# A change to a kernel

A Trainium2 kernel in raw Bass. Each change is traced through the code before it is run; then its result is given, and at the end why.

## The inputs

From the reference program:

~~~python
D_MODEL = 1024
BATCH = 1
SEQ = 1024
DEPTH = 1
DEC_BATCH = 8
DEC_SEQ = 4
PAST_LEN = 2048
PAGE_SIZE = 128
A_HEADS = 8
A_HD = 64
A_W = A_HEADS * A_HD
A_LORA_W = 64
A_LORA_A = 64
A_LORA_G = 128
LNX_EPS = 64e-5
L2_EPS = 1e-24
B_GROUPS = 4
B_GW = 128
B_W = B_GROUPS * B_GW
POOL_WINDOWS = (2, 4, 8, 16)
POOL_BUF = 15
C_HEADS = 8
C_HD = 64
C_W = C_HEADS * C_HD
C_KV = 2
C_HPG = C_HEADS // C_KV
C_KVW = C_KV * C_HD
CMP_BLOCK = 64
N_SEL = 16
WINDOW = 512
Q_BLOCK = 128
FORCE_SCORE = 1e4
NEG = -1e30
N_BUCKETS = 32
MAX_DIST = 128
N_MEM = 256
M_HEADS = 4
M_HD = 128
M_W = M_HEADS * M_HD
D_FF = 4 * D_MODEL
RMS_EPS = 1e-6
OFF_R = 0
OFF_WL = OFF_R + A_W
OFF_K = OFF_WL + A_LORA_W
OFF_V = OFF_K + A_W
OFF_AL = OFF_V + A_W
OFF_GL = OFF_AL + A_LORA_A
A_COLS = OFF_GL + A_LORA_G
OFF_POOL = A_COLS
OFF_Q = OFF_POOL + B_W
OFF_KV = OFF_Q + C_W
OFF_CG = OFF_KV + 6 * C_KVW
OFF_MG = OFF_CG + 3 * C_HEADS
N_IN = OFF_MG + 3 * D_MODEL
~~~

The reference program's inputs, by name, type and shape:

~~~text
x_prompt: float32 [1, 1024, 1024]
x_sample: float32 [8, 4, 1024]
state_rwkv: float32 [1, 8, 8, 64, 64]
state_shift: float32 [1, 8, 1792]
state_pool: float32 [1, 8, 15, 512]
cache_cmp_k: float32 [1, 160, 128, 2, 64]
cache_cmp_v: float32 [1, 160, 128, 2, 64]
cache_slc_k: float32 [1, 160, 128, 2, 64]
cache_slc_v: float32 [1, 160, 128, 2, 64]
cache_win_k: float32 [1, 8, 512, 2, 64]
cache_win_v: float32 [1, 8, 512, 2, 64]
cache_mem_k: float32 [1, 8, 256, 4, 128]
cache_mem_v: float32 [1, 8, 256, 4, 128]
page_table: int32 [8, 16]
mem_prompt: float32 [1, 256, 1024]
rel_bias: float32 [32, 8]
norm_mix_g: float32 [1, 1024]
w_in: float32 [1, 1024, 6680]
shift_mu: float32 [1, 1792]
rwkv_w0: float32 [1, 512]
rwkv_w2: float32 [1, 64, 512]
rwkv_a0: float32 [1, 512]
rwkv_a2: float32 [1, 64, 512]
rwkv_g2: float32 [1, 128, 512]
rwkv_kk: float32 [1, 512]
rwkv_ka: float32 [1, 512]
rwkv_rk: float32 [1, 8, 64]
rwkv_lnx_g: float32 [1, 512]
rwkv_lnx_b: float32 [1, 512]
pool_w: float32 [1, 4, 128, 128]
pool_scale: float32 [1, 512]
nsa_q_g: float32 [1, 64]
nsa_k_g: float32 [1, 3, 64]
w_br_a: float32 [1, 512, 1024]
w_br_b: float32 [1, 512, 1024]
w_br_c: float32 [1, 512, 1024]
w_out: float32 [1, 1024, 1024]
norm_memx_g: float32 [1, 1024]
norm_mem_g: float32 [1, 1024]
w_mq: float32 [1, 1024, 512]
w_mk: float32 [1, 1024, 512]
w_mv: float32 [1, 1024, 512]
mem_q_g: float32 [1, 128]
mem_k_g: float32 [1, 128]
w_mo: float32 [1, 512, 1024]
norm_ffn_g: float32 [1, 1024]
w_ff1: float32 [1, 1024, 4096]
w_ff2: float32 [1, 4096, 1024]
~~~

## The kernel

This version passes the check below. Parts that the changes do not touch are left out, as marked.

~~~python
from contextlib import ExitStack
import numpy as np
import concourse.bass as bass
from concourse import mybir
class Shared:
    pass
F32 = mybir.dt.float32
I32 = mybir.dt.int32
F32R = mybir.dt.float32r
ALU = mybir.AluOpType
ACT = mybir.ActivationFunctionType
AX = mybir.AxisListType
P = 128
# ... lines 14 to 16 left out
DB, DT = 8, 4
TS = DB * DT
T = TP + TS
NC3 = 3
NW = T // NC3
TAIL = 15 + TS
T0 = T - TAIL
NTI = TP // P
# ... lines 25 to 36 left out
RMS_EPS = 1e-6
# ... lines 38 to 44 left out
B_R, B_K, B_V, B_WA, B_G, B_POOL, B_Q = 0, 4, 8, 12, 13, 14, 18
# ... lines 46 to 122 left out
def stage_front(nc, K, xh, xl, at, ahead, mem_rows, s_mem_rows):
    ctx = ExitStack()
    HALF = 4 * P
    with ctx:
        sb = lambda name, shape: ctx.enter_context(nc.sbuf_tensor(name, shape, F32))
# ... lines 128 to 134 left out
        s_prow, s_x = K.sem("param_rows_in"), K.sems("x_in", 3)
# ... lines 136 to 140 left out
        half = lambda i, z: K.ps[:, 2 * (i % 2) + z, :].rearrange("p (k n) -> p k n", k=4)[:, :, 0:ntok(i)]
# ... lines 142 to 231 left out
        def _(e):
# ... lines 233 to 243 left out
            def spread(z):
# ... lines 245 to 323 left out
def raw_slots(nc, K, ctx, tag, kb, nraw):
    R = Shared()
    R.kb, R.nraw, R.at = kb, nraw, nc.sbuf_base
    R.raw = ctx.enter_context(nc.sbuf_tensor(tag + "_raw", [P, nraw, kb, P], F32))
    R.s_in = K.sems(tag + "_weights_in", nraw)
    return R
def weight_slots(nc, K, ctx, tag, kb, nraw=NRAW, ahead=None):
# ... lines 331 to 378 left out
def stage_proj_a(nc, K, xs, order, xh, xl, moves, ahead, lora, M, s_mem_rows):
# ... lines 380 to 384 left out
    with ctx:
# ... lines 386 to 540 left out
        def _(e):
# ... lines 542 to 584 left out
            e.tensor_scalar(M.rstd[:, :], M.rstd[:, :], 1.0 / D, RMS_EPS, ALU.mult, ALU.add).then_inc(s_mvar, 1)
# ... lines 586 to 620 left out
def stage_rwkv_prep(nc, K, xs, ld, lora):
    KK, A, L = K.oA, K.oB, K.oC
    w2, spread, rb, oh = lora.w2, lora.spread, lora.rb, lora.oh
    ctx = ExitStack()
    with ctx:
        sq = ctx.enter_context(nc.sbuf_tensor("rw_sq", [P, 2, T], F32))
        rt = ctx.enter_context(nc.sbuf_tensor("rw_root", [32 * NC3, NW], F32))
# ... lines 628 to 630 left out
        s_bmm, s_bcp, s_bst = (K.sem("rw_bias_" + x) for x in ("spread", "copied", "stored"))
# ... lines 632 to 647 left out
        def _(e):
# ... lines 649 to 659 left out
            def to_channels(c):
                if c >= 2:
                    e.wait_ge(s_spu, c - 1)
                head_spread(e, K, spread, c, rt, 3 * (c % 2)).then_inc(s_sp, 1)
# ... lines 664 to 688 left out
        def _(e):
# ... lines 690 to 699 left out
            def relax(c):
                if c >= 2:
                    e.wait_ge(s_relu, c - 1)
                e.activation(inv[:, c % 2, :], A[:, c, :], ACT.Identity, scale=K.p("rwkv_ka", c), bias=K.par[:, NPAR + c:NPAR + c + 1]).then_inc(s_rel, 1)
            for c in range(4):
                if c >= 2:
                    e.wait_ge(s_ss, c - 1)
                e.activation(sq[:, c % 2, :], xs[:, B_K + c, :], ACT.Square, scale=K.p("rwkv_kk", c)).then_inc(s_sq, 1)
            e.wait_ge(s_mx, 1)
            e.activation(rt[:, :], rt[:, :], ACT.Sqrt).then_inc(s_rt, 1)
# ... lines 710 to 727 left out
        def _(e):
# ... lines 729 to 743 left out
            e.tensor_scalar(rt[:, :], K.ps[0:32 * NC3, 6, 0:NW], 64.0, 1e-24, ALU.mult, ALU.max).then_inc(s_mx, 1)
            e.wait_ge(s_rt, 1)
            e.reciprocal(rt[:, :], rt[:, :]).then_inc(s_inv, 1)
# ... lines 747 to 759 left out
def stage_rwkv_sample(nc, K, xs, ld, stP, stS, rows_in, rows_out):
# ... lines 761 to 764 left out
    with ctx:
        sb = lambda nm, sh: ctx.enter_context(nc.sbuf_tensor("sm_" + nm, sh, F32))
# ... lines 767 to 781 left out
        ps = K.ps
# ... lines 783 to 896 left out
        def _(e):
# ... lines 898 to 907 left out
            e.scalar_tensor_tensor(G[:, :, :, :].rearrange("p c z n -> p c (z n)"), four(4), 3e38,
                                   K.c("maskE").unsqueeze(1).to_broadcast([P, 4, 64]), ALU.min, ALU.mult).then_inc(s_gm, 1)
# ... lines 910 to 921 left out
            def spread(c):
                e.tensor_tensor(SVB[:, c, :, :], SV[:, c, :].unsqueeze(1).to_broadcast([P, DB, 64]),
                                K.c("batchE").unsqueeze(2).to_broadcast([P, DB, 64]), ALU.mult).then_inc(s_svb, 1)
            def update(c):
# ... lines 926 to 930 left out
                e.tensor_tensor(st, st, last.to_broadcast([P, 4, 2, 64]), ALU.mult).then_inc(s_up, 1)
# ... lines 932 to 941 left out
def stage_rwkv_prompt(nc, K, xs, ld, S0, rows_in):
# ... lines 943 to 948 left out
    with ctx:
        sb = lambda nm, sh: ctx.enter_context(nc.sbuf_tensor("rs_" + nm, sh, F32))
# ... lines 951 to 961 left out
        sem = lambda nm: K.sem("rs_" + nm)
# ... lines 963 to 966 left out
        s_he, s_te, s_ze, s_ue = (sem("early_" + x) for x in ("half", "half_copied", "step", "updated"))
        s_hl, s_tl, s_zl, s_ul = (sem("late_" + x) for x in ("half", "half_copied", "step", "updated"))
        s_rh, s_rhc, s_sa, s_sac = sem("rhs"), sem("rhs_copied"), sem("corrections"), sem("corrections_copied")
        s_st, s_stu, s_y, s_yc = sem("state_sum"), sem("state_updated"), sem("outputs"), sem("outputs_copied")
        ps = K.ps
# ... lines 972 to 988 left out
        def _(e):
# ... lines 990 to 1017 left out
            def half(c, l, bank, done):
# ... lines 1019 to 1122 left out
        def _(e):
# ... lines 1124 to 1148 left out
            def mask_scores(c, dst, s_in, s_out):
# ... lines 1150 to 1152 left out
                e.scalar_tensor_tensor(dst[:, c % 3, :, :, :].rearrange("p h z c -> p h (z c)"), ps[:, 3, :].rearrange("p (h c) -> p h c", h=4), 3e38,
                                       both("pairQ").to_broadcast([P, 4, 2 * n]), ALU.min, ALU.mult).then_inc(s_out, 1)
# ... lines 1155 to 1178 left out
            def update_state(c):
# ... lines 1180 to 1187 left out
                e.tensor_tensor(new[:, :, :], new[:, :, :], fac[:, :, c:c + 1].to_broadcast([P, 4, n]), ALU.mult).then_inc(s_stu, 1)
# ... lines 1189 to 1223 left out
        def _(e):
# ... lines 1225 to 1252 left out
            def copy_rhs(c):
# ... lines 1254 to 1256 left out
                e.activation(RH[:, :, :], quarter(4, 0), ACT.Copy, scale=-1.0).then_inc(s_rhc, 1)
# ... lines 1258 to 1286 left out
        def _(e):
            for c in range(NCH):
# ... lines 1289 to 1292 left out
                e.tensor_tensor(XT(c), MR[:, c % 3, :, 0, :], K.c("lvl0Q").unsqueeze(1).to_broadcast([P, 4, n]), ALU.mult).then_inc(s_mp, 1)
# ... lines 1294 to 1300 left out
def stage_rwkv_out(nc, K, xs, xs_at, moves, kv_raw):
    Y = K.oA
    ctx = ExitStack()
    with ctx:
        free_at = xs_at + 4 * B_WA * T
        g2 = nc.alloc_sbuf_tensor_at("ro_g2", [P, 512], F32, offset=free_at)
        spread = nc.alloc_sbuf_tensor_at("ro_to_channels", [32 * NC3, 4 * P], F32, offset=free_at + 2048)
        sq = ctx.enter_context(nc.sbuf_tensor("ro_sq", [P, 2, T], F32))
        rkk = ctx.enter_context(nc.sbuf_tensor("ro_rk", [P, 2, T], F32))
        rt = ctx.enter_context(nc.sbuf_tensor("ro_root", [32 * NC3, NW], F32))
# ... lines 1311 to 1315 left out
        c3 = lambda ap: ap.rearrange("p (c n) -> p c n", c=NC3)
# ... lines 1317 to 1325 left out
        def _(e):
# ... lines 1327 to 1333 left out
            e.activation(rt[:, :], rt[:, :], ACT.Sqrt).then_inc(s_rt, 1)
        @block.tensor
        def _(e):
# ... lines 1337 to 1359 left out
            for c in range(4):
                if c >= 1:
                    e.wait_ge(s_spu, 2 * c - 1)
                head_spread(e, K, spread, c, rt, 0).then_inc(s_sp, 1)
# ... lines 1364 to 1367 left out
        def _(e):
            for c in range(4):
                e.wait_ge(s_mean, c + 1)
                e.scalar_tensor_tensor(c3(Y[:, c, :]), bank(c % 2), -1.0 / 64, c3(Y[:, c, :]), ALU.mult, ALU.add).then_inc(s_cen, 1)
# ... lines 1372 to 1378 left out
            e.tensor_scalar(rt[:, :], K.ps[0:32 * NC3, 6, 0:NW], LNX_EPS, None, ALU.add).then_inc(s_ve, 1)
            for c in range(4):
                e.wait_ge(s_bon, c + 1)
                e.tensor_tensor(c3(xs[:, B_V + c, :]), c3(xs[:, B_V + c, :]), bank(1), ALU.mult).then_inc(s_bonu, 1)
                if c + 2 < 4:
                    bonus_terms(c + 2)
                if c == 0:
                    e.wait_ge(s_rt, 1)
                    e.reciprocal(rt[:, :], rt[:, :]).then_inc(s_inv, 1)
            for c in range(4):
                e.wait_ge(s_sp, c + 1)
                e.tensor_tensor(c3(Y[:, c, :]), c3(Y[:, c, :]), bank(0), ALU.mult).then_inc(s_spu, 1)
# ... lines 1391 to 1396 left out
                e.tensor_tensor(c3(Y[:, c, :]), c3(Y[:, c, :]), bank(1), ALU.mult).then_inc(s_spu, 1)
# ... lines 1398 to 1408 left out
def load_spread(e, K, spread, heads, sem):
    for n in range(NC3):
        e.dma_start(spread[32 * n:32 * n + 8, :], head_map(K, heads)).then_inc(sem, 16)
# ... lines 1412 to 1414 left out
        mm = e.matmul(K.ps[32 * n:32 * n + 32, bank, 0:NW], pick, sq[:, NW * n:NW * n + NW],
                      start=c == 0, stop=c == 3)
    return mm
def head_spread(e, K, spread, c, rt, bank):
    for n in range(NC3):
        mm = e.matmul(K.ps[:, bank + n, 0:NW], spread[32 * n:32 * n + 8, P * c:P * c + P], rt[32 * n:32 * n + 8, :],
                      start=True, stop=True)
    return mm
# ... lines 1423 to 1427 left out
def stage_kv(nc, K, kvt, xh, xl, near, cb, b31, idx, raw, wh1, wl1, ahead, order):
    HW = KVG // 2
    ctx = ExitStack()
    with ctx:
# ... lines 1432 to 1439 left out
        tile = lambda i: (P * i, 0) if i < NTI else (T - P, P - TS)
        @block.sync
        def _(e):
# ... lines 1443 to 1450 left out
            e.dma_start(K.d["s_state_pool"][0, :, 0:15 - DT, :], K.d["state_pool"][0, :, DT:15, :]).then_inc(K.out_sem("tail_stored"), 16)
        @block.gpsimd
        def _(e):
# ... lines 1454 to 1458 left out
            for h in range(8):
                e.dma_start(near[:, h, :], bass.AP(tensor=v, offset=h * BVL + REV - 2 * P + 1, ap=[[1, P], [1, 2 * P]])).then_inc(s_bt, 16)
                e.dma_start(cb[:, h, :], bass.AP(tensor=v, offset=h * BVL + REV + 63 - 64 * 14 - P + 1, ap=[[1, P], [64, 30]]),
# ... lines 1462 to 1502 left out
def stage_projections(nc, K, qT, EP, ES, kvt, xh, xl, ahead):
    ctx = ExitStack()
    with ctx:
        sb = lambda nm, sh: ctx.enter_context(nc.sbuf_tensor("pp_" + nm, sh, F32))
# ... lines 1507 to 1513 left out
        sem = lambda nm: K.sem("pp_" + nm)
        s_in, s_g, s_t, s_tc = sem("pool_in"), sem("kv_gain_in"), sem("state_turned"), sem("state_copied")
        s_v, s_r, s_k = sem("kv_mean"), sem("kv_rooted"), sem("kv_normed")
# ... lines 1517 to 1519 left out
        K.kv_stores = 6 + 4 + 2
        order = [B_POOL + g for g in range(4)] + [B_Q + c for c in range(4)]
# ... lines 1522 to 1525 left out
        def _(e):
# ... lines 1527 to 1533 left out
            for z, nm in enumerate(names):
                lo = NTI - 4 if z >= 4 else 0
                e.dma_start(pr("p_" + nm), kvt[:, lo:NTI, P * z:P * z + P]).then_inc(s_out, 16)
                if z < 4:
                    e.dma_start(K.d["s_" + nm][0].rearrange("b t g d -> (b t) (g d)"), kvt[0:TS, NTI, P * z:P * z + P]).then_inc(s_out, 16)
# ... lines 1539 to 1546 left out
        def _(e):
# ... lines 1548 to 1574 left out
            e.wait_ge(s_tc, 1)
# ... lines 1576 to 1582 left out
        def _(e):
            def take(m):
                e.wait_ge(W.s_mm, m + 1)
                b = banks(m)
                if m < 4:
# ... lines 1588 to 1590 left out
                    e.activation(K.utail[:, B_POOL + m, :], b[:, 2, NW - TAIL:NW], ACT.Copy)
                    e.drain().then_inc(s_ext, 1)
                else:
                    e.activation(qT[:, m - 4, :].rearrange("p (c n) -> p c n", c=NC3), b[:, :, 0:NW], ACT.Copy)
                e.drain().then_inc(s_raw, 1)
            def scaled(g):
                for n in range(NC3):
# ... lines 1598 to 1600 left out
                    if n < 2:
                        mm = e.activation(EP[:, g, 15 + NW * n:15 + NW * n + NW], o[:, 0:NW], ACT.Copy, scale=K.p("pool_scale", g))
                    else:
                        e.activation(EP[:, g, 15 + 2 * NW:LP], o[:, 0:LAST], ACT.Copy, scale=K.p("pool_scale", g))
                        mm = e.activation(ES[:, g, :, 15:], o[:, LAST:NW].rearrange("p (b t) -> p b t", t=DT), ACT.Copy, scale=K.p("pool_scale", g))
# ... lines 1606 to 1608 left out
            for z in range(2):
                e.wait_ge(s_v, z + 1)
                m, cnt = (P, 16) if z == 0 else (TS, 2)
                e.activation(ss[0:m, z, :, 0:cnt], ss[0:m, z, :, 0:cnt], ACT.Sqrt).then_inc(s_r, 1)
# ... lines 1613 to 1623 left out
            e.activation(kvt[0:TS, NTI, 768:KVG], kvt[0:TS, NTI, 768:KVG], ACT.Sigmoid)
            take(7)
        @block.vector
        def _(e):
            def key_norm(z, m, lo, hi):
# ... lines 1629 to 1635 left out
                e.tensor_scalar(ss[0:m, z, :, 0:2 * nt], ss[0:m, z, :, 0:2 * nt], 1.0 / 64, RMS_EPS, ALU.mult, ALU.add).then_inc(s_v, 1)
                e.wait_ge(s_r, z + 1)
                e.reciprocal(ss[0:m, z, :, 0:2 * nt], ss[0:m, z, :, 0:2 * nt])
                e.drain()
                for s in range(2):
                    kk = kvt[0:m, lo:hi, 256 + 256 * s:384 + 256 * s].rearrange("p i (g d) -> p i g d", g=2)
                    e.tensor_tensor(kk, kk, ss[0:m, z, s, 0:2 * nt].rearrange("p (i g) -> p i g", g=2).unsqueeze(3).to_broadcast([m, nt, 2, 64]), ALU.mult)
                    e.drain()
                    for i in range(lo, hi):
                        k2 = kvt[0:m, i, 256 + 256 * s:384 + 256 * s].rearrange("p (g d) -> p g d", g=2)
                        e.tensor_tensor(k2, k2, kg[0:m, s, :].unsqueeze(1).to_broadcast([m, 2, 64]), ALU.mult)
# ... lines 1647 to 1657 left out
                e.tensor_tensor(a[:, 15:31], a[:, 15:31], K.c("poolcnt")[:, 16 * g:16 * g + 16], ALU.mult)
                e.scalar_tensor_tensor(ES[:, g, :, 15:], s[:, :, 15:], inv, ES[:, g, :, 15:], ALU.mult, ALU.subtract)
                e.drain()
                e.tensor_tensor(EP[:, g, 15:31], a[:, 15:31], EP[:, g, 15:31], ALU.subtract)
                e.drain().then_inc(s_d, 1)
            low_block(e, W, 0)
            low_block(e, W, 1)
            e.memset(EP[:, :, 0:15], 0.0)
            e.wait_ge(s_g, 16)
            key_norm(0, P, 0, NTI)
            key_norm(1, TS, NTI, NTI + 1)
            e.drain().then_inc(s_k, 1)
            e.wait_ge(s_t, 1)
            for g in range(4):
                e.tensor_copy(ES[:, g, :, 0:15], K.ps[:, 7, 120 * g:120 * g + 120].rearrange("p (b t) -> p b t", t=15))
            e.drain().then_inc(s_tc, 1)
            low_block(e, W, 2)
            differences(0)
            low_block(e, W, 3)
            differences(1)
            low_block(e, W, 4)
            differences(2)
            low_block(e, W, 5)
            differences(3)
            low_block(e, W, 6)
            low_block(e, W, 7)
def stage_nsa_keys(nc, K, qT, kvt, kcd, vc, kh, kl, ksn, kwn, near, nearT, cb, b31, va, vbd, EP, ES, tail):
    scale = 0.125
    ctx = ExitStack()
    with ctx:
        sb = lambda nm, sh: ctx.enter_context(nc.sbuf_tensor("nk_" + nm, sh, F32))
        kc, sq, rt = sb("kc", [P, 16]), sb("sq", [P, 16]), sb("rt", [P, 16])
        qsq, qrt, spread = sb("q_sq", [P, 2, T]), sb("q_root", [32 * NC3, NW]), sb("q_to_channels", [32 * NC3, 4 * P])
        block = ctx.enter_context(nc.Block())
# ... lines 1692 to 1706 stand in the diff
            e.wait_ge(s_tc, 1)
            for b, at, c0, w in pieces:
                e.dma_start(K.d["p_state_shift"][0, :, c0:c0 + w], tail[14:15, b, at:at + w]).then_inc(s_tout, 16)
            for b, at, c0, w in pieces:
                e.dma_start(K.d["s_state_shift"][0, :, c0:c0 + w], tail[15 + DT - 1:TAIL:DT, b, at:at + w]).then_inc(s_tout, 16)
        @block.tensor
        def _(e):
            blk, ident = K.c("blk"), K.c("ident")
# ... lines 1715 to 1779 stand in the diff
                e.wait_ge(s_t, z + 1)
                cs = slice(512 * (z % 2), 512 * (z % 2) + 512)
                for g in range(2):
                    src = K.ps[64 * g:64 * g + 64, z, :]
# ... lines 1784 to 1792 stand in the diff
                e.activation(qsq[:, c % 2, :], qT[:, c, :], ACT.Square).then_inc(s_qs, 1)
            keys(0)
            keys(1)
            e.wait_ge(s_v, 1)
            e.activation(rt[:, :], rt[:, :], ACT.Sqrt).then_inc(s_r, 1)
            e.wait_ge(s_qv, 1)
            e.activation(qrt[:, :], qrt[:, :], ACT.Sqrt).then_inc(s_qr, 1)
            keys(2)
            keys(3)
# ... lines 1802 to 1807 stand in the diff
                          K.c("shiftrow")[64:128, :].unsqueeze(2).to_broadcast([64, 2, 2 * TP]))
# ... lines 1809 to 1853 stand in the diff
def gather(e, dst, cache, idx, b):
    rows = cache[0].rearrange("g (e s) h d -> (g e) (s h d)", s=SLOTS)
    return e.indirect_dma_start(dst, None, rows, bass.IndirectOffsetOnAxis(ap=idx[:, b:b + 1], axis=0))
def sample_homes(nc, low):
    M = Shared()
    at = lambda nm, off, sh: nc.alloc_sbuf_tensor_at("sa_" + nm, sh, F32, offset=off)
    M.bias = at("bias", low.x, [P, SROW])
    M.page = at("block_pages", low.x + 10400, [P, SLOTS * P])
    M.keys = at("keys_odd", low.x + 10400, [P, SLOTS * P])
    M.window = at("window_keys_odd", low.x + 18592, [P, 4, P])
    M.total = at("block_sums", low.x + 20640, [P, P])
    M.kc = at("block_keys", low.x + 22688, [P, DB, SCM])
    M.vcb = at("block_values_near", TOP - 4096, [SCM, DB, P])
    M.gates = at("prompt_gates", TOP - 4864, [P, NTI, 24])
    return M
def stage_nsa_prompt(nc, K, qT, kvt, kcd, va, vbd, kh, kl, near, nearT, cb, idx, sk, wk, M):
    units = [(i, g) for i in range(NTI) for g in range(2)]
    NU = len(units)
    KINDS = "sw"
    NPT = 4
    NB = 2 * DB
    cached = {u: [u - 4] if u < 12 else [2 * u - 16, 2 * u - 15] for u in range(4, NU)}
    def tiles(i):
        return [("s", j) for j in range(i + 1)] + [("w", j) for j in range(max(0, i - 4), i + 1)]
    def shade(i, kind, j):
        return "near" if j >= i - 1 else "edge" if kind == "w" and j == i - 4 else ""
    def looks(u):
        i, g = units[u]
        out = [("cmp", 0, [])] if g == 0 else []
        nn, far, w0 = min(2, i + 1), max(0, i - 1), max(0, i - 3)
        for a in range(4):
            out.append(("near", a, [("s", i + 1 - nn, nn), ("w", i + 1 - nn, nn)]))
            if far and i < 4:
# ... lines 1887 to 1925 left out
    with ctx:
        sb = lambda nm, sh, d=F32: ctx.enter_context(nc.sbuf_tensor("np_" + nm, sh, d))
# ... lines 1928 to 1944 left out
        def _(e):
            ident = K.c("ident")
            done = {"turn": 0, "shift": 0}
            def look(u, c):
# ... lines 1949 to 1956 left out
                if form == "cmp":
                    for h in range(8):
                        mm = e.matmul(o[:, 16 * h:16 * h + 16], QA[:, i % 2, h, :].bitcast(F32), kcd[:, h // 4, :], start=True, stop=True)
# ... lines 1960 to 2022 left out
            def final(u):
                i, g = units[u]
                e.wait_ge(s_scaled, u + 1)
                for b in range(2):
# ... lines 2027 to 2029 left out
                    mm = e.matmul(o, vbd[:, P * (2 * g + b):P * (2 * g + b) + P], cT[:, i % 2, :], start=False, stop=True)
# ... lines 2031 to 2056 left out
        def _(e):
            def queries_low(i):
                e.wait_ge(s_qh, 2 * i + 2)
                for pp in (0, 64):
                    src, at = qT[pp:pp + 64, :, P * i:P * i + P], QA[pp:pp + 64, i % 2, pp // 64::2, :]
                    mm = e.tensor_tensor(QA[64 - pp:128 - pp, i % 2, pp // 64::2, :], src, at.bitcast(F32), ALU.subtract)
                mm.then_inc(s_ql, 1)
            def see(u, c):
# ... lines 2065 to 2070 left out
                if form == "cmp":
                    e.tensor_tensor(sc[:, :, :], o[:, 0:P].rearrange("p (h j) -> p h j", h=8), cb[:, :, 14 - 2 * i:30 - 2 * i],
# ... lines 2073 to 2076 left out
                    e.tensor_tensor(sc[:, :, :], sc[:, :, :], cm[:, :].unsqueeze(2).to_broadcast([P, 8, 16]), ALU.subtract).then_inc(s_ca, 1)
                elif form == "cached":
                    if a % 2 == 0:
                        e.tensor_copy(M.kc[:, a // 2, :], o[:, 0:SCM]).then_inc(s_seen, 1)
# ... lines 2081 to 2091 left out
                else:
                    at = 0
                    for kind, j, n in pieces:
                        z, w = KINDS.index(kind), P * n
                        if form == "near":
                            mm = e.tensor_tensor_reduce(o[:, at:at + w], o[:, at:at + w], near[:, 4 * g + a, 2 * P - w:2 * P], 1.0, 3 * NEG,
# ... lines 2098 to 2103 left out
            def compressed(u):
# ... lines 2105 to 2108 left out
                e.tensor_tensor(sc[:, :, :], sc[:, :, :], K.c("cmask")[:, 14 - 2 * i:30 - 2 * i].unsqueeze(1).to_broadcast([P, 8, 16]), ALU.mult)
                e.reciprocal(cs[:, :], cs[:, :])
# ... lines 2111 to 2113 left out
                e.tensor_tensor(sc[:, :, :], sc[:, :, :], cs[:, :].unsqueeze(2).to_broadcast([P, 8, 16]), ALU.mult).then_inc(s_cp, 1)
# ... lines 2115 to 2119 left out
            def biased(G):
# ... lines 2121 to 2129 left out
                by = nearT[:, j - i + 1, 4 * g:4 * g + 4, :] if how == "near" else K.c("edgeT").unsqueeze(1).to_broadcast([P, 4, P])
                e.tensor_tensor(PT[:, G % NPT, :].rearrange("p (h n) -> p h n", h=4), K.ps[:, G % 2, :].rearrange("p (h n) -> p h n", h=4), by,
                                ALU.add).then_inc(s_add, 1)
            def scale(u):
# ... lines 2134 to 2136 left out
                e.reciprocal(co[:, :, :], got[:, :, :, 64])
# ... lines 2138 to 2142 left out
                e.tensor_tensor(O[:, :, :, :], got[:, :, :, 0:64], co[:, :, :].unsqueeze(3).to_broadcast([P, 2, 4, 64]),
                                ALU.mult).then_inc(s_scaled, 1)
            e.tensor_scalar(QB[64:128, :, :].rearrange("p b (h n) -> p (b h) n", n=P),
                            K.c("ident")[64:128, :].unsqueeze(1).to_broadcast([64, 8, P]), 0.0, None, ALU.mult).then_inc(s_clear, 1)
# ... lines 2147 to 2156 left out
            for u in range(NU):
# ... lines 2158 to 2161 left out
                for k in range(n):
# ... lines 2163 to 2173 left out
                    if k == at["turn"] and u >= 1:
                        scale(u - 1)
            scale(NU - 1)
        @block.scalar
        def _(e):
            def queries_high(i, pp):
                if i >= 2:
                    e.wait_ge(s_sc, gbase[2 * i - 2])
                e.activation(QA[pp:pp + 64, i % 2, pp // 64::2, :], qT[pp:pp + 64, :, P * i:P * i + P], ACT.Copy).then_inc(s_qh, 1)
# ... lines 2183 to 2288 left out
def stage_sample_attn(nc, K, kvt, qT, ksn, kwn, idx, sk, wk, low, M, moves, first):
# ... lines 2290 to 2294 left out
    bias, sk1, wk1, kc = M.bias, M.keys, M.window, M.kc
# ... lines 2296 to 2304 left out
    S = [at(f"scores{q}", low.tail + off, [P, SROW]) for q, off in enumerate((34976, 24576))]
    sq, rt = at("block_squares", low.x + 20640, [P, DB, SCM]), at("block_roots", low.x + 21664, [P, DB, SCM])
# ... lines 2307 to 2321 left out
    with nc.Block() as block:
        s_hz, s_g, s_r, s_qb = (K.sem("sa_" + x) for x in ("gates_by_head", "rows_stored", "rows_in", "queries_set"))
        s_k, s_wk = (K.sems("sa_" + x, DB) for x in ("keys_in", "window_in"))
        s_t, s_tc, s_s, s_n, s_ev = (K.sem("sa_" + x) for x in ("turned", "turned_copied", "scores", "new_scores", "scores_out"))
        s_near, s_sq, s_sm, s_v, s_r2, s_kc = (K.sem("sa_" + x) for x in (
# ... lines 2327 to 2369 left out
        def _(e):
# ... lines 2371 to 2377 left out
            e.dma_start(K.gscr[:, 0:768], kvt[0:TS, NTI, 0:768]).then_inc(s_g, 16)
# ... lines 2379 to 2387 left out
            for q in range(2):
                for t in range(DT):
                    e.dma_start(grow[t:P:DT, q, :], bass.AP(tensor=g, offset=KVG * (16 * q + t) + 768, ap=[[DT * KVG, 4], [3, 8], [1, 3]])).then_inc(s_r, 16)
            for z, c0 in enumerate((384, 640)):
                e.dma_start(vnew[0:DT, :, z, :], bass.AP(tensor=g, offset=c0, ap=[[KVG, DT], [DT * KVG, DB], [1, P]])).then_inc(s_r, 16)
# ... lines 2393 to 2398 left out
            e.wait_ge(s_s, NTURN)
# ... lines 2400 to 2411 left out
        def _(e):
            ident, blk = K.c("ident"), K.c("blk16")
            rows = lambda b: slice(32 * (b % 4), 32 * (b % 4) + 32)
            def turn(G):
# ... lines 2416 to 2420 left out
                if G >= 2:
                    e.wait_ge(s_tc, G - 1)
# ... lines 2423 to 2426 left out
            def score(G):
                b, z = order[G]
                e.wait_ge(s_tc, G + 1)
                if b == 4:
                    e.wait_ge(s_ev, 2 + z)
                e.matmul(K.ps[rows(b), z, :], Qbd[:, b, :], KT[:, G % RING, :], start=True, stop=True).then_inc(s_s, 1)
# ... lines 2433 to 2435 left out
            def new_scores(b):
# ... lines 2437 to 2443 left out
                e.matmul(K.ps[rows(b), 5, 16:16 + SCM], Qbd[:, b, :], kc[:, b, :], start=True, stop=True).then_inc(s_n, 1)
# ... lines 2445 to 2500 left out
            e.wait_ge(s_tc, NTURN)
# ... lines 2502 to 2504 left out
            e.wait_ge(s_r, 16 * (2 * DT + 2))
# ... lines 2506 to 2515 left out
        def _(e):
            def copy(G):
                e.wait_ge(s_t, G + 1)
                if G >= RING:
                    e.wait_ge(s_s, G - RING + 1)
                e.activation(KT[:, G % RING, :], K.ps[:, 6 + G % 2, :], ACT.Copy).then_inc(s_tc, 1)
            def root():
                e.wait_ge(s_v, 1)
                e.activation(rt[:, :, :], rt[:, :, :], ACT.Sqrt).then_inc(s_r2, 1)
# ... lines 2525 to 2557 left out
            e.wait_ge(s_s, NTURN)
# ... lines 2559 to 2564 left out
        def _(e):
            def block_keys():
                e.tensor_tensor(sq[:, :, :], kc[:, :, :], kc[:, :, :], ALU.mult).then_inc(s_sq, 1)
                e.wait_ge(s_sm, 1)
                e.tensor_scalar(rt[:, :, :].rearrange("p b j -> p (b j)"), K.ps[:, 5, 256:512], 1.0 / 64, RMS_EPS, ALU.mult, ALU.add).then_inc(s_v, 1)
# ... lines 2570 to 2572 left out
                e.scalar_tensor_tensor(kc[:, :, :], kc[:, :, :], K.p("kg_cmp", 0), rt[:, :, :], ALU.mult, ALU.mult).then_inc(s_kc, 1)
            def scores_out(q, z):
                e.wait_ge(s_s, 2 * NTG * (2 * q + 1) + 2 * z + 2)
# ... lines 2576 to 2638 left out
            def to_channels(q):
                e.wait_ge(s_ot, q + 1)
                t = K.ps[0:64, 0, 0:P].rearrange("p (b h t) -> p b h t", b=4, h=8)
                for h in range(8):
                    mm = e.tensor_copy(K.oC[64 * (h % 2):64 * (h % 2) + 64, h // 2, TP + 16 * q:TP + 16 * q + 16].rearrange("p (b t) -> p b t", t=DT),
                                       t[:, :, h, :])
                mm.then_inc(s_fin, 1)
            e.tensor_copy(gates[:, :].rearrange("p (h z) -> p h z", z=3),
                          kvt[0:TS, NTI, 768:KVG].rearrange("p (z h) -> p h z", z=3)).then_inc(s_hz, 1)
# ... lines 2648 to 2670 left out
            e.wait_ge(s_r, 16 * (2 * DT + 2))
# ... lines 2672 to 2677 left out
def stage_merge(nc, K, h, xh, xl, oh, lows, first, soon):
# ... lines 2679 to 2682 left out
    with ctx:
        sb = lambda nm, sh, dt=F32: ctx.enter_context(nc.sbuf_tensor("me_" + nm, sh, dt))
# ... lines 2685 to 2812 left out
def stage_merged_query(nc, K, w, wq, h, hh, hl, x, q, h_at, soon):
    slot_bytes = 2 * KD * P * 4
    raw, near = soon.raw, soon.near
# ... lines 2816 to 2819 left out
    with nc.Block() as block:
# ... lines 2821 to 2894 left out
        def _(e):
            def merged_high(c):
                e.activation(hh[:, :, chunk(c)], h[:, :, chunk(c)], ACT.Copy).then_inc(s_hh, 1)
# ... lines 2898 to 2913 left out
            def norm_high(c):
                e.wait_ge(s_nrm, c + 1)
                e.wait_ge(s_mm, count(c, KD - 1))
                e.activation(hh[:, :, chunk(c)], sq[:, :, :], ACT.Copy).then_inc(s_xh, 1)
            e.activation(hh[:, KD - 1, chunk(0)], h[:, KD - 1, chunk(0)], ACT.Copy).then_inc(s_hh, 1)
# ... lines 2919 to 2937 left out
        def _(e):
            def merged_low(c):
                e.wait_ge(s_hh, c + 1)
                e.tensor_tensor(hl[:, :, chunk(c)], h[:, :, chunk(c)], hh[:, :, chunk(c)].bitcast(F32), ALU.subtract).then_inc(s_hl, 1)
# ... lines 2942 to 2953 left out
            def variance(c):
                e.wait_ge(s_sum, c + 1)
                e.tensor_scalar(rstd[:, c % 2, :], K.ps[:, 4 + c % 2, 0:NW], 1.0 / D, RMS_EPS, ALU.mult, ALU.add).then_inc(s_var, 1)
# ... lines 2957 to 3015 left out
def stage_ffn(nc, K, xh, xl, xl32, x, ahead, at):
    GB = 4
    NG = 4 * D // P // GB
    RING = GB + 1
# ... lines 3020 to 3031 left out
    with ctx:
        W = ahead
        W.pre, W.s_mm = W.nraw, K.sem("ff_product")
        hh = ctx.enter_context(nc.sbuf_tensor("ff_hidden_high", [P, RING, T], F32R))
# ... lines 3036 to 3044 left out
        c3 = lambda ap: ap.rearrange("p (c n) -> p c n", c=NC3)
# ... lines 3046 to 3183 left out
def stage_mem(nc, K, q, x, w, xh, xl, xl32, h_at, ahead, first):
# ... lines 3185 to 3200 left out
    with nc.Block() as block:
        s_mk, s_mv, s_k, s_v, s_w = K.sem("mm_keys_in"), K.sem("mm_values_in"), K.sems("mm_s_keys_in", 2), K.sems("mm_s_values_in", 2), K.sems("mm_w_in", 2)
        s_qs, s_qc = K.sem("mm_q_rows_summed"), K.sem("mm_q_rows_copied")
        s_qsa, s_qsv, s_qn, s_qv, s_qr, s_rq, s_kg, s_z, s_q = (K.sem("mm_" + n) for n in (
            "q_squared_act", "q_squared_dve", "q_summed", "q_mean", "q_root", "q_rstd_set", "keys_gained", "s_queries_zero", "s_queries_set"))
        s_s, s_mx, s_ex, s_pr, s_pt, s_ptc, s_o, s_oh, s_ol = (K.sem("mm_" + n) for n in (
            "scores", "max", "exps", "probs", "probs_turned", "probs_copied", "values", "o_high_set", "o_low_set"))
        s_t, s_tc, s_ss, s_smx, s_sex, s_spr, s_spt, s_sptc, s_so, s_soc, s_sot, s_soh, s_sol = (K.sem("mm_s_" + n) for n in (
# ... lines 3209 to 3666 left out
def stage_store(nc, K, x):
    ctx = ExitStack()
    with ctx:
        rows = ctx.enter_context(nc.sbuf_tensor("so_rows", [P, 3, D], F32))
        block = ctx.enter_context(nc.Block())
        s_t, s_a, s_v = K.sem("so_turned"), K.sem("so_copied_act"), K.sem("so_copied_dve")
# ... lines 3673 to 3710 left out
def build(nc, aps):
    with ExitStack() as ctx:
        K = Shared()
        K.d = aps
        K.turn = {}
        K.n_prow = sum(2 if n in ("nsa_q_g", "kg_cmp") else 6 if n == "shift_mu" else 1 for n, _ in PARAMS)
        K.live = []
        def sem(name):
            K.live.append(nc.alloc_semaphore(name))
            return K.live[-1]
# ... lines 3721 to 3724 left out
        K.sem = sem
        stores = {n: nc.alloc_semaphore(n) for n in ("tail_stored", "kv_stored", "stPo_stored", "stSo_stored", "stSi_stored", "xn_again", "merge_w_in", "s_keys_near", "s_window_near", "s_keys_next", "s_window_next", "s_bias_in", "kv_w_in0", "kv_w_in1", "kv_rows_stored", "pool_rows_stored",
                                                      "mk_stored", "so_stored0", "so_stored1", "so_stored2")}
        K.out_sem = lambda name: stores[name]
        K.sems = lambda name, n: [K.sem(f"{name}{i}") for i in range(n)]
        K.c = lambda name: K.cst[:, CCOL[name][0]:CCOL[name][0] + CCOL[name][1]]
        K.p = lambda name, k: K.par[:, PCOL[name] + k:PCOL[name] + k + 1]
        sb = lambda name, shape: ctx.enter_context(nc.sbuf_tensor(name, shape, F32))
        K.ps = ctx.enter_context(nc.psum_tensor("ps", [P, 8, 512], F32))
        K.cst = sb("cst", [P, RESIDENT])
        K.par = sb("par", [P, NPAR + 4])
        low = Shared()
        utail_at = -(-nc.sbuf_base // 32) * 32
        K.utail = sb("utail", [P, B_Q, TAIL])
        K.shT = sb("shT", [P, NSHIFT, DB])
# ... lines 3740 to 3743 left out
        K.slab_at = slab
        K.oA, K.oB, K.oC = (on_slab(n, 4 * z, 4) for z, n in enumerate(("oA", "oB", "oC")))
        K.x_dram = nc.dram_tensor("x_channel_major", (P, KD * T), F32).ap()
        K.xh_dram = nc.dram_tensor("xn_high", (P, KD * T), F32R).ap()
        K.xl_dram = nc.dram_tensor("xn_low", (P, KD * T), F32R).ap()
        K.mkT_dram = nc.dram_tensor("mem_keys_turned", (P, 4 * 256), F32).ap()
        K.mv_dram = nc.dram_tensor("mem_values", (P, 2 * 512), F32).ap()
        K.bvec = nc.dram_tensor("bias_vectors", (8, BVL), F32).ap()
        K.gscr = nc.dram_tensor("sample_rows", (TS, KVG), F32).ap()
# ... lines 3753 to 3764 left out
        with nc.sbuf_tensor("xs", [P, NSHIFT, T], F32) as xs:
            xh, xl = on_slab("xn_h", 0, KD, F32R), on_slab("xn_l", KD, KD, F32R)
            ld = on_slab("ld", 12, 4)
            with ExitStack() as c0:
# ... lines 3769 to 3772 left out
                with nc.sbuf_tensor("xT", [P, KD, T], F32) as K.xT:
# ... lines 3774 to 3776 left out
                lora.w2, lora.spread, lora.rb, lora.oh = (c0.enter_context(nc.sbuf_tensor("rw_" + n, sh, F32)) for n, sh in (
# ... lines 3778 to 3783 left out
            with nc.sbuf_tensor("stP", [P, 4, 64], F32) as stP, nc.sbuf_tensor("state_rows_in", [P, 2, 8, 64], F32) as rows_near:
# ... lines 3785 to 3787 left out
                with nc.sbuf_tensor("stS", [P, 4, DB, 64], F32) as stS:
# ... lines 3789 to 3791 left out
        with ExitStack() as c1:
            s1 = lambda name, shape: c1.enter_context(nc.sbuf_tensor(name, shape, F32))
            kvt = s1("kvt", [P, NTI + 1, KVG])
            b31, ksn, kwn = s1("b31", [P, 8]), s1("ksn", [P, TS]), s1("kwn", [P, TS])
            qT = on_slab("qT", 12, 4)
            near_at = nc.sbuf_base
            near, cb = s1("near", [P, 8, 2 * P]), s1("cb", [P, 8, 30])
            idx = c1.enter_context(nc.sbuf_tensor("s_page_rows", [P, DB], mybir.dt.uint32))
            with ExitStack() as c2:
                sc = lambda name, shape: c2.enter_context(nc.sbuf_tensor(name, shape, F32))
# ... lines 3802 to 3807 left out
                tail = sc("tail_rows", [TAIL, B_Q, P])
                kcd, vc = sc("kcd", [P, 2, 16]), sc("vc", [16, P])
                kh, kl = (c2.enter_context(nc.sbuf_tensor(n, [P, 2, 2, TP], F32R)) for n in ("keys_high", "keys_low"))
                nearT, va, vbd = sc("near_turned", [P, 2, 8, P]), sc("values_ones", [P, 2, NTI, 2, 65]), sc("vc_by_head", [P, 512])
# ... lines 3812 to 3824 left out
        with nc.sbuf_tensor("h", [P, KD, T], F32) as h:
            hh, hl = on_slab("h_h", 0, KD, F32R), on_slab("h_l", KD, KD, F32R)
# ... lines 3827 to 3880 left out
~~~

## The check

Each version is built for the chip and then run in the instruction-level simulator with its race detector on. The run must end, and the outputs must be finite and agree with the reference within bounds. A version can fail by a data race, a semaphore race, a deadlock, NaN or inf, wrong values, a read of memory that it has not written, or a refusal by the build. The simulator fills memory that was never written with NaN and refuses most reads of bytes that still belong to an earlier tile. The race detector takes semaphore waits and drains, with what follows from them, as order. Queue order serves between TensorE's matmuls and transposes, except in the row-tile case below; on another engine it does not order a compute instruction's write after an earlier compute instruction's read, whatever the distance. It also counts as data races, when nothing orders them, two engines on one PSUM bank and 32-partition quadrant, reads included; two matmuls from different row tiles of one tiling mode into one bank and quadrant; and two Pool instructions in which different Q7 cores both read or both write the same 16 partitions, the cores being counted from each operand's start partition. A wait on an engine's compute instruction covers its earlier compute instructions. Most reads of SBUF or PSUM bytes last written under another tensor's name are refused, padding included.

## Change 1, to the kernel above

~~~diff
--- before.py
+++ after.py
@@ -1692,15 +1692,14 @@
         s_t, s_c, s_new, s_m, s_sq, s_s, s_v, s_r = (K.sem("nk_" + x) for x in (
             "turned", "copied", "new_turned", "means", "squared", "summed", "mean_sq", "rooted"))
         s_nr, s_l, s_nt, s_vc, s_vr = (K.sem("nk_" + x) for x in ("near_shifted", "keys_low", "near_turned", "vc_copied", "vc_spread"))
-        s_fl, s_fc, s_vb, s_nc, s_ntc = (K.sem("nk_" + x) for x in (
-            "biases_flipped", "biases_copied", "vc_by_head_set", "new_copied", "near_copied"))
+        s_fl, s_cbf, s_fc, s_vb, s_nc, s_ntc = (K.sem("nk_" + x) for x in (
+            "biases_flipped", "block_biases_flipped", "biases_copied", "vc_by_head_set", "new_copied", "near_copied"))
         s_map, s_qs, s_qm, s_qv, s_qr, s_qi, s_qp, s_qu = (K.sem("nk_q_" + x) for x in (
             "map_in", "squared", "summed", "mean", "rooted", "inverted", "spread", "spread_used"))
         s_tt, s_tc, s_tout, s_prow = K.sem("tail_turned"), K.sem("tail_copied"), K.out_sem("tail_stored"), K.out_sem("pool_rows_stored")
         pieces = [(b, at, c0, w) for b in range(NSHIFT) for at, (c0, w) in zip((0, 64), BLOCKS[b])]
         K.tail_stores = 2 * len(pieces) + 1
         c3 = lambda ap: ap.rearrange("p (c n) -> p c n", c=NC3)
-        qbank = lambda c: 4 if c % 2 == 0 else 0
         @block.sync
         def _(e):
             load_spread(e, K, spread, "H", s_map)
@@ -1715,65 +1714,72 @@
             def query_means(c):
                 e.wait_ge(s_qs, c + 1)
                 head_means(e, K, "H", c, qsq[:, c % 2, :], 7).then_inc(s_qm, 1)
-            for b in range(B_Q):
-                mm = e.transpose(K.ps[0:TAIL, b // 4, P * (b % 4):P * (b % 4) + P], K.utail[:, b, :], ident)
-            mm.then_inc(s_tt, 1)
-            e.matmul(K.ps[:, 6, 0:240], K.c("flip"), cb[:, :, :].rearrange("p h n -> p (h n)"), start=True, stop=True)
-            e.wait_ge(s_tc, 1)
+            def turn_near(b):
+                e.wait_ge(s_l, b + 1)
+                z, hh = b // 2, 4 * (b % 2)
+                for h in range(4):
+                    mm = e.transpose(K.ps[:, b, P * h:P * h + P], near[:, hh + h, P * z:P * z + P], ident)
+                mm.then_inc(s_nt, 1)
+            def to_channels(c):
+                if c >= 1:
+                    e.wait_ge(s_qu, c)
+                head_spread(e, K, spread, c, qrt, 4).then_inc(s_qp, 1)
             for a in range(4):
                 mm = e.matmul(K.ps[:, a, :], K.c("flip"), near[:, 2 * a:2 * a + 2, :].rearrange("p h n -> p (h n)"), start=True, stop=True)
             mm.then_inc(s_fl, 1)
+            query_means(0)
+            query_means(1)
+            e.matmul(K.ps[:, 6, 0:240], K.c("flip"), cb[:, :, :].rearrange("p h n -> p (h n)"), start=True, stop=True).then_inc(s_cbf, 1)
             for i in range(NTI):
                 e.matmul(K.ps[:, 4, 2 * i:2 * i + 2], kvt[:, i, 0:P], blk[:, 30:32], start=True, stop=True)
             for i in range(NTI):
                 mm = e.matmul(K.ps[0:16, 5, 0:P], blk[:, 30 - 2 * i:46 - 2 * i], kvt[:, i, P:2 * P], start=i == 0, stop=i == NTI - 1)
             mm.then_inc(s_m, 1)
-            query_means(0)
-            query_means(1)
-            e.wait_ge(s_fc, 1)
+            e.wait_ge(s_nr, 1)
             for z in range(4):
                 for i in range(4):
                     mm = e.transpose(K.ps[:, z, P * i:P * i + P], kvt[:, 4 * (z % 2) + i, 256 + 256 * (z // 2):384 + 256 * (z // 2)], ident)
                 mm.then_inc(s_t, 1)
             query_means(2)
             query_means(3)
+            e.wait_ge(s_fc, 1)
             e.transpose(K.ps[:, 6, 0:TS], kvt[0:TS, NTI, 256:384], ident[0:TS, 0:TS])
             e.transpose(K.ps[:, 6, TS:2 * TS], kvt[0:TS, NTI, 512:640], ident[0:TS, 0:TS]).then_inc(s_new, 1)
             e.wait_ge(s_sq, 1)
             e.matmul(K.ps[:, 4, 32:48], K.c("headsum"), sq[:, :], start=True, stop=True).then_inc(s_s, 1)
             e.wait_ge(s_vc, 1)
             e.matmul(K.ps[:, 5, 0:P], K.c("rep16")[0:16, :], vc[:, :], start=True, stop=True).then_inc(s_vr, 1)
-            e.wait_ge(s_nr, 1)
-            for b in range(4):
-                e.wait_ge(s_l, b + 1)
-                z, hh = b // 2, 4 * (b % 2)
-                for h in range(4):
-                    mm = e.transpose(K.ps[:, b, P * h:P * h + P], near[:, hh + h, P * z:P * z + P], ident)
-                mm.then_inc(s_nt, 1)
+            turn_near(0)
+            turn_near(1)
             e.wait_ge(s_map, 16 * NC3)
             e.wait_ge(s_qi, 1)
             e.wait_ge(s_v, 1)
             e.wait_ge(s_vb, 1)
             e.wait_ge(s_nc, 1)
-            for c in range(4):
-                if c == 1:
-                    e.wait_ge(s_ntc, 3)
-                if c >= 2:
-                    e.wait_ge(s_qu, c - 1)
-                head_spread(e, K, spread, c, qrt, qbank(c)).then_inc(s_qp, 1)
+            to_channels(0)
+            turn_near(2)
+            to_channels(1)
+            turn_near(3)
+            to_channels(2)
+            e.wait_ge(s_ntc, 4)
+            e.wait_ge(s_qv, 1)
+            for b in range(B_Q):
+                mm = e.transpose(K.ps[0:TAIL, b // 4 if b < 16 else 7, P * (b % 4):P * (b % 4) + P], K.utail[:, b, :], ident)
+            mm.then_inc(s_tt, 1)
+            to_channels(3)
         @block.gpsimd
         def _(e):
-            e.wait_ge(s_tc, 1)
-            e.dma_start(K.d["p_state_pool"][0, 0].rearrange("t (b n) -> t b n", n=P), tail[0:15, B_POOL:B_Q, :]).then_inc(s_prow, 16)
-            for b in range(DB):
-                e.dma_start(K.d["s_state_pool"][0, b, 15 - DT:15, :].rearrange("t (b n) -> t b n", n=P),
-                            tail[15 + DT * b:15 + DT * b + DT, B_POOL:B_Q, :]).then_inc(s_prow, 16)
             e.memset(va[:, :, :, :, 64:65], 1.0)
             for z in range(2):
                 e.tensor_copy(va[:, z, :, :, 0:64], kvt[:, 0:NTI, 384 + 256 * z:512 + 256 * z].rearrange("p i (g d) -> p i g d", g=2))
             for g in range(4):
                 e.tensor_copy(K.oB[:, g, 0:TP], EP[:, g, 15:])
                 e.tensor_copy(K.oB[:, g, TP:T].rearrange("p (b t) -> p b t", t=DT), ES[:, g, :, 15:])
+            e.wait_ge(s_tc, 1)
+            e.dma_start(K.d["p_state_pool"][0, 0].rearrange("t (b n) -> t b n", n=P), tail[0:15, B_POOL:B_Q, :]).then_inc(s_prow, 16)
+            for b in range(DB):
+                e.dma_start(K.d["s_state_pool"][0, b, 15 - DT:15, :].rearrange("t (b n) -> t b n", n=P),
+                            tail[15 + DT * b:15 + DT * b + DT, B_POOL:B_Q, :]).then_inc(s_prow, 16)
         @block.scalar
         def _(e):
             def keys(z):
@@ -1784,9 +1790,6 @@
                     e.activation(kh[0:64, z // 2, g, cs], src, ACT.Copy)
                     mm = e.activation(kh[64:128, z // 2, g, cs], src, ACT.Copy)
                 mm.then_inc(s_c, 1)
-            e.wait_ge(s_tt, 1)
-            e.activation(tail[:, :, :].rearrange("p b n -> p (b n)"),
-                         K.ps[0:TAIL, 0:5, :].rearrange("p a n -> p (a n)")[:, 0:B_Q * P], ACT.Copy).then_inc(s_tc, 1)
             for c in range(4):
                 if c >= 2:
                     e.wait_ge(s_qm, c - 1)
@@ -1802,6 +1805,9 @@
             for b in range(4):
                 e.wait_ge(s_nt, b + 1)
                 e.activation(nearT[:, b // 2, 4 * (b % 2):4 * (b % 2) + 4, :], K.ps[:, b, :].rearrange("p (h n) -> p h n", h=4), ACT.Copy).then_inc(s_ntc, 1)
+            e.wait_ge(s_tt, 1)
+            e.activation(tail[:, 0:16, :].rearrange("p b n -> p (b n)"), K.ps[0:TAIL, 0:4, :].rearrange("p a n -> p (a n)"), ACT.Copy)
+            e.activation(tail[:, 16:B_Q, :].rearrange("p b n -> p (b n)"), K.ps[0:TAIL, 7, 0:(B_Q - 16) * P], ACT.Copy).then_inc(s_tc, 1)
         @block.vector
         def _(e):
             e.tensor_copy(kl[64:128, :, :, :].rearrange("p z g n -> p z (g n)"),
@@ -1809,45 +1815,51 @@
             e.wait_ge(s_fl, 1)
             e.tensor_tensor(near[:, :, :].rearrange("p (a h) n -> p a h n", h=2), K.ps[:, 0:4, :].rearrange("p a (h n) -> p a h n", h=2),
                             b31[:, 0:8].rearrange("p (a h) -> p a h", h=2).unsqueeze(3).to_broadcast([P, 4, 2, 2 * P]), ALU.subtract).then_inc(s_nr, 1)
+            e.wait_ge(s_cbf, 1)
             e.tensor_copy(cb[:, :, :].rearrange("p h n -> p (h n)"), K.ps[:, 6, 0:240]).then_inc(s_fc, 1)
             e.wait_ge(s_m, 1)
             e.tensor_copy(kc[:, :], K.ps[:, 4, 0:16])
             e.tensor_copy(vc[:, :], K.ps[0:16, 5, 0:P]).then_inc(s_vc, 1)
             e.drain()
             e.tensor_tensor(sq[:, :], kc[:, :], kc[:, :], ALU.mult).then_inc(s_sq, 1)
-            e.wait_ge(s_qm, 4)
-            e.tensor_scalar(qrt[:, :], K.ps[0:32 * NC3, 7, 0:NW], 1.0 / scale ** 2, RMS_EPS / scale ** 2, ALU.mult, ALU.add).then_inc(s_qv, 1)
-            e.wait_ge(s_s, 1)
-            e.tensor_scalar(rt[:, :], K.ps[:, 4, 32:48], 1.0 / 64, RMS_EPS, ALU.mult, ALU.add).then_inc(s_v, 1)
-            e.wait_ge(s_r, 1)
-            e.reciprocal(rt[:, :], rt[:, :])
-            e.drain()
-            e.scalar_tensor_tensor(kc[:, :], kc[:, :], K.p("kg_cmp", 0), rt[:, :], ALU.mult, ALU.mult)
-            e.drain()
-            for g in range(2):
-                for half in range(2):
-                    e.tensor_copy(kcd[64 * half:64 * half + 64, g, :], kc[64 * g:64 * g + 64, :])
-            e.wait_ge(s_vr, 1)
-            e.tensor_tensor(vbd[:, :].rearrange("p (g a d) -> p g a d", g=2, a=4),
-                            K.ps[:, 5, 0:P].rearrange("p (g d) -> p g d", g=2).unsqueeze(2).to_broadcast([P, 2, 4, 64]),
-                            K.c("own16").rearrange("p (g a) -> p g a", g=2).unsqueeze(3).to_broadcast([P, 2, 4, 64]), ALU.mult).then_inc(s_vb, 1)
-            e.wait_ge(s_qr, 1)
-            e.reciprocal(qrt[:, :], qrt[:, :]).then_inc(s_qi, 1)
-            e.wait_ge(s_new, 1)
-            e.tensor_copy(ksn[:, :], K.ps[:, 6, 0:TS])
-            e.tensor_copy(kwn[:, :], K.ps[:, 6, TS:2 * TS]).then_inc(s_nc, 1)
-            for z in range(4):
+            def keys_low(z):
                 e.wait_ge(s_c, z + 1)
                 cs = slice(512 * (z % 2), 512 * (z % 2) + 512)
                 for g in range(2):
                     src, hi = K.ps[64 * g:64 * g + 64, z, :], kh[64 * g:64 * g + 64, z // 2, g, cs].bitcast(F32)
                     mm = e.tensor_tensor(kl[0:64, z // 2, g, cs], src, hi, ALU.subtract)
                 mm.then_inc(s_l, 1)
-            for c in range(4):
+            def queries(c):
                 e.wait_ge(s_qp, c + 1)
-                b = qbank(c)
-                e.scalar_tensor_tensor(c3(qT[:, c, :]), c3(qT[:, c, :]), K.p("nsa_q_g", 0), K.ps[:, b:b + 3, 0:NW],
+                e.scalar_tensor_tensor(c3(qT[:, c, :]), c3(qT[:, c, :]), K.p("nsa_q_g", 0), K.ps[:, 4:7, 0:NW],
                                        ALU.mult, ALU.mult).then_inc(s_qu, 1)
+            e.wait_ge(s_s, 1)
+            e.tensor_scalar(rt[:, :], K.ps[:, 4, 32:48], 1.0 / 64, RMS_EPS, ALU.mult, ALU.add).then_inc(s_v, 1)
+            e.wait_ge(s_qm, 4)
+            e.tensor_scalar(qrt[:, :], K.ps[0:32 * NC3, 7, 0:NW], 1.0 / scale ** 2, RMS_EPS / scale ** 2, ALU.mult, ALU.add).then_inc(s_qv, 1)
+            keys_low(0)
+            e.wait_ge(s_vr, 1)
+            e.tensor_tensor(vbd[:, :].rearrange("p (g a d) -> p g a d", g=2, a=4),
+                            K.ps[:, 5, 0:P].rearrange("p (g d) -> p g d", g=2).unsqueeze(2).to_broadcast([P, 2, 4, 64]),
+                            K.c("own16").rearrange("p (g a) -> p g a", g=2).unsqueeze(3).to_broadcast([P, 2, 4, 64]), ALU.mult).then_inc(s_vb, 1)
+            keys_low(1)
+            e.wait_ge(s_r, 1)
+            e.reciprocal(rt[:, :], rt[:, :])
+            e.wait_ge(s_qr, 1)
+            e.reciprocal(qrt[:, :], qrt[:, :]).then_inc(s_qi, 1)
+            e.scalar_tensor_tensor(kc[:, :], kc[:, :], K.p("kg_cmp", 0), rt[:, :], ALU.mult, ALU.mult)
+            e.wait_ge(s_new, 1)
+            e.tensor_copy(ksn[:, :], K.ps[:, 6, 0:TS])
+            e.tensor_copy(kwn[:, :], K.ps[:, 6, TS:2 * TS]).then_inc(s_nc, 1)
+            e.drain()
+            for g in range(2):
+                for half in range(2):
+                    e.tensor_copy(kcd[64 * half:64 * half + 64, g, :], kc[64 * g:64 * g + 64, :])
+            keys_low(2)
+            queries(0)
+            keys_low(3)
+            for c in range(1, 4):
+                queries(c)
 SS, SWN, SCM = PAST + DT, 512 + DT, 32
 SROW = SS + SWN + SCM
 SLOTS = PAST // P
~~~

### Trace

1. The hunks in diff order.
- Setup: adds `s_cbf`, drops `qbank`.
- TensorE: flips of `near` go first (banks 0-3), then query means 0-1 (bank 7), the `cb` flip (bank 6), the means (banks 4, 5), key turns (0-3), `turn_near`, `to_channels` on banks 4-6, and the tail turns late on banks 0-3 and 7.
- Pool: the `tail` stores move behind the `va`/`oB` copies.
- ScalarE: the `tail` copy moves to the end, split in two.
- VectorE: `s_cbf` wait added, `keys_low` interleaved, `rt`, `qrt`, `kc`, `ksn`, `kwn` reordered, drains moved, `qT` scaling always from banks 4-6.

2. Banks 0-3. Does a key turn overwrite a flip not yet read? `e.wait_ge(s_nr, 1)` stands before the turns, and `s_nr` is raised by the VectorE subtraction that reads those four banks. The write of `near` itself follows `s_fl`, so TensorE has finished reading it. Both directions are covered.

3. Bank 6 and `cb`. The flip raises `s_cbf`; VectorE waits on it before copying back into `cb` and raising `s_fc`; TensorE waits `s_fc` before turning the new keys into bank 6 columns 0:64. The reads of `ksn`/`kwn` raise `s_nc`, awaited before `to_channels(0)`. Ordered.

4. Banks 4 and 5. The means raise `s_m`. The head sum into bank 4 columns 32:48 waits `s_sq`, which lies behind the `kc` copy. The spread into bank 5 waits `s_vc`, raised by the `vc` copy. `to_channels(0)` writes banks 4, 5, 6 after `s_v`, `s_vb`, `s_nc`, which cover the last readers. For c = 1, 2, 3 it waits `s_qu` 1, 2, 3, so one bank trio is reused only after its reader ends.

5. `turn_near` in banks 0-3. For b = 0 it waits `s_l` 1; `keys_low(0)` raised that after `s_c` 1, so both ScalarE and VectorE have read bank 0. The same holds for b = 3 with `s_l` 4. ScalarE reads bank b after `s_nt` b+1. No two engines share a bank there.

6. Tail turns. `B_Q` is 18 and `TAIL` is 15 + 32 = 47. Blocks 0..15 fill banks 0-3 (b = 15 lands in bank 3, columns 384:512); blocks 16 and 17 go to bank 7, columns 0:256. Is bank 7 free? `e.wait_ge(s_qv, 1)` follows VectorE's read of the query means. Are banks 0-3 free? `s_ntc` 4 covers the `nearT` copies. The ScalarE copies take 16 × 128 = 2048 and 2 × 128 = 256 elements, matching sizes. `s_tc` is on the second copy, and a wait on it covers the first, so the Sync and Pool stores follow both.

7. Deadlock. Can TensorE and VectorE wait on each other? VectorE reaches `s_s`: TensorE needs `s_fc`, `s_sq` and `s_qs` 4, all earlier on their queues; `s_qs` 3 and 4 need `s_qm` 1 and 2, given early. `keys_low(0)` needs `s_c` 1 from `keys(0)`, needing `s_t` 1, which needs only `s_nr`. TensorE's `turn_near(1)` needs `s_l` 2, before VectorE's `s_r`. `to_channels(0)` needs `s_qi` and `s_nc`, raised before `keys_low(2)`. `turn_near(2)` needs `s_l` 3, then `queries(0)` needs `s_qp` 1, already given. `turn_near(3)` needs `s_l` 4, after `queries(0)`. The last tail wait needs `s_ntc` 4, which follows `s_nt` 4. Pool's wait on `s_tc` holds nothing else up. No cycle.

8. Early VectorE order. `sq` reads `kc` after `e.drain()`, as before. The later overwrite of `kc` comes after `s_s`, which TensorE gives only after `s_sq`, so that write-after-read is ordered. The `qrt` chain is `s_qv`, `s_qr`, then an in-place reciprocal; TensorE reads it after `s_qi`. These close.

9. The block-key root. The lines are now:
`e.wait_ge(s_r, 1)`
`e.reciprocal(rt[:, :], rt[:, :])`
`e.wait_ge(s_qr, 1)`
`e.reciprocal(qrt[:, :], qrt[:, :]).then_inc(s_qi, 1)`
`e.scalar_tensor_tensor(kc[:, :], kc[:, :], K.p("kg_cmp", 0), rt[:, :], ALU.mult, ALU.mult)`
The former text had `e.drain()` between the reciprocal of `rt` and the product that reads `rt`. What orders that write before the read now? The `rt` reciprocal raises no semaphore. `s_qr` comes from ScalarE's square root of `qrt`, which waits `s_qv`; VectorE raised `s_qv` well before the `rt` reciprocal, so the wait carries nothing about it. `s_qi` is raised after it, yet nothing VectorE waits on between there and the product derives from `s_qi`. `s_new` is waited only after the product, and the next drain stands after `kwn`.

10. Could the intervening `qrt` reciprocal serve as order? The Trainium skill's VectorE page says a same-engine read-after-write is not made safe by the engine's flush; it reports that one intervening op removed the stale read in its measurements, and also that the vendor's compiler treats such a pair as needing a semaphore. The check counts waits and drains as order, and the distance is one instruction. The passing code points the same way: `tensor_copy(kc)`, then `tensor_copy(vc)`, then a drain before `sq` reads `kc`, although one op already lies between; `differences` likewise drains after the `ES` instruction before reading `a`. So the pair on `rt`, 16 columns on 128 partitions, stands unordered.

11. The neighbouring drain. `kc` is written by the product, then `ksn` and `kwn` copies, then `e.drain()`, then the four `kcd` copies read `kc`. That read is ordered. `queries(c)` touches a separate `qT` chunk for each c. `keys_low` writes `kl[0:64]`, disjoint from the opening copy to `kl[64:128]`.

12. Pool's reordered copies read `kvt`, `EP` and `ES`, complete from the earlier stage, and write `va` and `oB`, which the printed body of this stage does not touch otherwise. Later waits on the store semaphores are in lines left out; the store counts are unchanged. Operands are legal: Pool touches no PSUM.

13. Weighing: banks, counts and waits of the reordering hold and no deadlock appears. The lost drain between the `rt` reciprocal and its reader is present on every schedule, since both sit on one queue with no wait between that covers the first. Values in the simulator would probably still be right, so the expected first failure is a report of a data race on `rt`. The remaining doubt is whether the one intervening VectorE instruction is accepted as order.

Verdict before the run: it fails with a data race (chance of passing: 20 in 100).

### Result

The version failed with a data race.

~~~text
RaceCondition: Single-core race (core 0)
READ(nk_rt) without proper synchronization with prior op WRITE(nk_rt) which is DVE instruction #615, but this READ is only synchronized with DVE instructions through #609.
Prior Instruction I-10019 : DVE Reciprocal wait:S[nk_rooted]>=1 out=[dt.float32@nk_rt_set:[[16, 128], [1, 16]]] in=[dt.float32@nk_rt_set:[[16, 128], [1, 16]]] 
Current Instruction I-10022 : DVE TensorScalarPtr out=[dt.float32@nk_kc_set:[[16, 128], [1, 16]]] in=[dt.float32@nk_kc_set:[[16, 128], [1, 16]], dt.float32@par_set+80:[[85, 128], [1, 1]], dt.float32@nk_rt_set:[[16, 128], [1, 16]]] op0=AluOpType.mult reverse0=False op1=AluOpType.mult reverse1=False apply_transpose=False is_tensor_scalar_addr=False is_scalar_tensor_tensor=True is_tensor_tensor_scan=False negate_second_output=False 
~~~

## Trying a fix

Step 9 found it: #615, I-10019, is the reciprocal of `rt`; I-10022 is the `kc` product, synchronized only through #609. The intervening `qrt` reciprocal supplies no order. The product needs a drain before it, best placed after `s_qi`'s raiser, so both reciprocals are issued first.

~~~diff
--- before.py
+++ after.py
@@ -1848,4 +1848,5 @@
             e.wait_ge(s_qr, 1)
             e.reciprocal(qrt[:, :], qrt[:, :]).then_inc(s_qi, 1)
+            e.drain()
             e.scalar_tensor_tensor(kc[:, :], kc[:, :], K.p("kg_cmp", 0), rt[:, :], ALU.mult, ALU.mult)
             e.wait_ge(s_new, 1)
~~~

The drain makes VectorE finish the write of `rt` before the product reads it; the later drain still covers `kc` before the `kcd` copies. No semaphore, count or memory is added, and the drain waits on VectorE alone, so no cycle arises. The remaining risk is a second fault that the first one hid, perhaps in a later bank reuse; the printed waits show none, so a pass is likely. Chance of passing: 90 in 100.

The patched version passed the check.

The run confirms that one `e.drain()` ahead of the `kc` product closes the reported race and that the check finds no second fault; it was not run on a chip. The patch cures the fault, since the write of `rt` now ends before its read. A drain is not the only cure: by the check's statement a wait on an engine's compute instruction covers its earlier compute instructions, so a wait on `s_qi` before the product would also order the pair, and the drain could as well stand directly after the `rt` reciprocal.

## Why change 1 failed

The check takes waits and drains as order, as its statement says; a write and a read on VectorE's queue need one of them between. Before the change, the drain straight after the `rt` reciprocal protected the product. On the chip, by the measurements cited in step 10, one intervening op may hide the stale read; that is an observation, not a guarantee.

The trace in hindsight. The verdict was right. Step 9 decided it: it listed the lines between write and read and showed that `s_qr` descends from `s_qv`, raised earlier, so it carries nothing about `rt`. Step 10 weighed the intervening instruction and kept the pair unordered.

Step 7 says `s_t` 1 needs only `s_nr`; TensorE's queue also waits `s_qs` 1 and 2 in the first two query means, which ScalarE raises without a wait, so no cycle follows. The counts of step 6 hold: 16 blocks fill banks 0-3, two fill columns 0:256 of bank 7, with copies of 2048 and 256 elements.

The result settles the doubt in step 13: the checker does not accept one intervening VectorE instruction as order. The pass of the patched version, with one added drain, supports the bank and deadlock steps 2 to 8 under the simulator. Step 12 left the later store waits to unprinted lines.

To carry over. When a change reorders the instructions of an engine other than TensorE, or moves or removes a drain there, check each read of bytes that the engine wrote earlier, and each write of bytes that it read or wrote earlier, for a drain or wait still between, whatever the distance; a wait helps only if its chain of increments begins at or after the earlier access.
